# A change to a kernel

A Trainium2 kernel in Tile. Each change is traced through the code before it is run; then its result is given, and at the end why.

## The inputs

From the reference program:

~~~python
D_MODEL = 2048
BATCH = 1
SEQ = 512
DEPTH = 1
CHUNK = 64
N_BRANCH = 3
EPS = 1e-6
HG_DK = 128
HG_DV = 128
HG_WIDTH = D_MODEL // 2
HG_HEADS = HG_WIDTH // HG_DK
HG_VWIDTH = HG_HEADS * HG_DV
S5_WIDTH = D_MODEL // 2
S5_GROUP = 16
S5_GROUPS = S5_WIDTH // S5_GROUP
S5_STATE = 64
FOX_DH = 128
FOX_WIDTH = D_MODEL // 2
FOX_HEADS = FOX_WIDTH // FOX_DH
Q_BLOCK = 128
IN_SIZES = (HG_WIDTH, HG_WIDTH, HG_VWIDTH, HG_VWIDTH,
            S5_WIDTH, S5_WIDTH,
            FOX_WIDTH, FOX_WIDTH, FOX_WIDTH, FOX_HEADS, FOX_WIDTH,
            N_BRANCH * D_MODEL)
IN_WIDTH = sum(IN_SIZES)
kernel_name = 'hybrid_hgrn2_s5_fox_gated_merge'
_drawn_inputs = setup_inputs
def setup_inputs(seed: int = 0) -> dict:
    key = jax.random.key(seed)
    ks = jax.random.split(key, 24)
    f32 = jnp.float32
    nrm = lambda k, shape, s: jax.random.normal(k, shape, f32) * s
    n_idx = jnp.arange(S5_STATE, dtype=f32)
    return {
        'x': nrm(ks[0], (BATCH, SEQ, D_MODEL), 1.0),
        'norm_g': 1.0 + nrm(ks[1], (DEPTH, D_MODEL), 0.02),
        'w_in': nrm(ks[2], (DEPTH, D_MODEL, IN_WIDTH), D_MODEL ** -0.5),
        'b_gate': nrm(ks[3], (DEPTH, N_BRANCH * D_MODEL), 0.02),
        'fox_bf': jax.random.uniform(ks[4], (DEPTH, FOX_HEADS), f32, 1.0, 4.0),
        'hg_lb': nrm(ks[5], (DEPTH, HG_WIDTH), 0.1),
        'hg_norm_g': 1.0 + nrm(ks[6], (DEPTH, HG_VWIDTH), 0.02),
        's5_a_re': -0.5 + nrm(ks[7], (DEPTH, S5_GROUPS, S5_STATE), 0.01),
        's5_a_im': math.pi * n_idx + nrm(ks[8], (DEPTH, S5_GROUPS, S5_STATE), 0.01),
        's5_log_dt': jax.random.uniform(ks[9], (DEPTH, S5_GROUPS), f32, math.log(1e-3), math.log(1e-1)),
        's5_b_re': nrm(ks[10], (DEPTH, S5_GROUPS, S5_STATE, S5_GROUP), (2 * S5_GROUP) ** -0.5),
        's5_b_im': nrm(ks[11], (DEPTH, S5_GROUPS, S5_STATE, S5_GROUP), (2 * S5_GROUP) ** -0.5),
        's5_c_re': nrm(ks[12], (DEPTH, S5_GROUPS, S5_GROUP, S5_STATE), (2 * S5_STATE) ** -0.5),
        's5_c_im': nrm(ks[13], (DEPTH, S5_GROUPS, S5_GROUP, S5_STATE), (2 * S5_STATE) ** -0.5),
        's5_d': nrm(ks[14], (DEPTH, S5_WIDTH), 1.0),
        's5_w_glu': nrm(ks[15], (DEPTH, S5_WIDTH, 2 * S5_WIDTH), S5_WIDTH ** -0.5),
        'w_br_a': nrm(ks[16], (DEPTH, HG_VWIDTH, D_MODEL), HG_VWIDTH ** -0.5),
        'w_br_b': nrm(ks[17], (DEPTH, S5_WIDTH, D_MODEL), S5_WIDTH ** -0.5),
        'w_br_c': nrm(ks[18], (DEPTH, FOX_WIDTH, D_MODEL), FOX_WIDTH ** -0.5),
        'w_out': nrm(ks[19], (DEPTH, D_MODEL, D_MODEL), D_MODEL ** -0.5),
        'final_g': 1.0 + nrm(ks[20], (D_MODEL,), 0.02),
    }
def setup_inputs(seed=0):
    import zlib
    import numpy as np
    out = dict(_drawn_inputs(seed))
    spreads = {}
    factors = {'norm_g': 3.586,
     'b_gate': 8.0,
     'hg_norm_g': 24.294,
     's5_a_re': 64.0,
     's5_a_im': 64.0,
     's5_log_dt': 64.0,
     's5_b_re': 64.0,
     's5_b_im': 64.0,
     's5_c_re': 64.0,
     's5_c_im': 64.0,
     'final_g': 8.252}
    for name, (base, spread) in spreads.items():
        noise = np.random.default_rng([zlib.crc32(name.encode()), seed]).standard_normal(out[name].shape)
        drawn = base * np.exp(spread * noise) if base else spread * noise
        out[name] = __import__('jax').numpy.asarray(drawn.astype(out[name].dtype))
    for name, factor in factors.items():
        out[name] = (out[name] * factor).astype(out[name].dtype)
    return out
~~~

## The kernel

This version passes the check below. Parts that the changes do not touch are left out, as marked.

~~~python
import math
from contextlib import ExitStack
import concourse.bass as bass
import concourse.tile as tile
from concourse import mybir
from concourse._compat import with_exitstack
F32 = mybir.dt.float32
F32R = mybir.dt.float32r
BF16 = mybir.dt.bfloat16
I32 = mybir.dt.int32
U8 = mybir.dt.uint8
AF = mybir.ActivationFunctionType
ALU = mybir.AluOpType
MULT, ADD, SUB, MAX, MIN = ALU.mult, ALU.add, ALU.subtract, ALU.max, ALU.min
P = 128
T = 512
NT = T // P
D = 2048
KD = D // P
W = 1024
KW = W // P
H = 8
EPS = 1e-6
CHUNK = 64
NCH = T // CHUNK
K2, T2 = KD // 2, T // 2
LEVELS = (1, 2, 4, 8, 16, 32, 64)
NPAIR = 32
QP = 4
NQ = NPAIR // QP
L = 4
NC = T // L
AHEAD = 200
NEG = -1.0e30
MAGIC = 12582912.0
# ... lines 36 to 41 left out
PI_CLAMP = 3.1415925
GELU_S = math.sqrt(2.0 / math.pi)
@with_exitstack
def hybrid_kernel(ctx: ExitStack, tc: tile.TileContext, a: dict, out: bass.AP, dbg=None):
    nc = tc.nc
    V, S, G, TE = nc.vector, nc.scalar, nc.gpsimd, nc.tensor
    tt, ts, stt = V.tensor_tensor, V.tensor_scalar, V.scalar_tensor_tensor
    const = ctx.enter_context(tc.tile_pool(name="const", bufs=1))
    wp = ctx.enter_context(tc.tile_pool(name="wp", bufs=2))
    ps = ctx.enter_context(tc.tile_pool(name="ps", bufs=4, space=bass.MemoryType.PSUM))
    sm = ctx.enter_context(tc.tile_pool(name="sm", bufs=4, space=bass.MemoryType.PSUM))
    def acc(name):
        return ps.tile([P, 512], F32, tag="acc", name=name)
    def small(name):
        return sm.tile([P, 512], F32, tag="small", name=name)
    def load_const(key, shape, dt=F32, pool=const):
        t = pool.tile(shape, dt, name=key + "_t")
        nc.gpsimd.dma_start(t, a[key])
        return t
    early = {}
    def split(src, hi, lo):
        S.copy(hi, src)
        tt(lo, src, hi.bitcast(F32), SUB)
    def stream(key, g, k0, nk, n, dst=None):
        if (key, g, k0) in early:
            return early.pop((key, g, k0))
        with tc.high_priority(offset=AHEAD):
            raw = wp.tile([P, nk, n], F32, tag="wraw", name="wraw", bufs=3)
            nc.sync.dma_start(raw, a[key][g][:, k0 * n:(k0 + nk) * n].rearrange("p (k n) -> p k n", k=nk))
            if dst is None:
                hi = wp.tile([P, nk, n], F32R, tag="whi", name="whi", bufs=2)
                lo = wp.tile([P, nk, n], F32R, tag="wlo", name="wlo", bufs=2)
# ... lines 74 to 76 left out
        return hi, lo
    def mm3(o, wh, wl, mh, ml, first, last, swap=False):
        if swap:
            wh, wl, mh, ml = mh, ml, wh, wl
        for i, (l_, r_) in enumerate(((wh, mh), (wh, ml), (wl, mh))):
            TE.matmul(o, l_, r_, start=first and i == 0, stop=last and i == 2)
    def proj_cm(key, g, nk_all, mh, ml, mk=acc, n=256, order=None):
        step = 1024 // n
        outs = [mk(f"{key}{g}_{c}") for c in range(n // P)]
        order = order or range(0, nk_all, step)
        for k0 in order:
            hi, lo = stream(key, g, k0, step, n)
            for c, o in enumerate(outs):
                cs = slice(c * P, (c + 1) * P)
                for k in range(step):
                    mm3(o, hi[:, k, cs], lo[:, k, cs], mh(k0 + k), ml(k0 + k),
                        k0 == order[0] and k == 0, k0 == order[-1] and k == step - 1)
        return outs
    def proj_tm(key, g, nk_all, sh, sl, n, mk=acc, step=4):
        outs = [mk(f"{key}{g}_{t}") for t in range(NT)]
        for k0 in range(0, nk_all, step):
            hi, lo = stream(key, g, k0, step, n)
            for t, o in enumerate(outs):
                for k in range(step):
                    mm3(o[:, :n], hi[:, k, :], lo[:, k, :], sh(k0 + k, t), sl(k0 + k, t),
                        k0 + k == 0, k0 + k == nk_all - 1, swap=True)
        return outs
    def rsqrt(pool, o, x, n):
        r = pool.tile([P, n], F32, tag="rsq_r", name="rsq_r")
        t = pool.tile([P, n], F32, tag="rsq_t", name="rsq_t")
        S.activation(r, x, AF.Ln)
        S.activation(r, r, AF.Exp, scale=-0.5)
        tt(t, r, r, MULT)
        tt(t, t, x, MULT)
        ts(t, t, -0.5, 1.5, MULT, ADD)
        tt(o, r, t, MULT)
    def cmul(o_r, o_i, a_r, a_i, b_r, b_i, t1, t2):
        tt(t1, a_r, b_r, MULT)
        tt(t2, a_i, b_i, MULT)
        tt(o_r, t1, t2, SUB)
        tt(t1, a_r, b_i, MULT)
        tt(t2, a_i, b_r, MULT)
        tt(o_i, t1, t2, ADD)
    def use_ln_exp():
        tc.keep_in_program_order(S.preload_act_table_set("natural_log_exp_and_others"))
    ident = const.tile([P, P], F32, name="ident")
    nc.scalar.dma_start(ident, a["c_ident"])
    ones = const.tile([P, P], F32, name="ones")
    V.memset(ones, 1.0)
    use_ln_exp()
    L_, R_ = "left", "right"
    def pool(name, side):
        cm = tc.tile_pool(name=name, bufs=1, side=side)
        return cm.__enter__(), lambda: cm.__exit__(None, None, None)
    par = const.tile([P, 3, NPAIR], F32, name="par")
    nc.scalar.dma_start(par, a["s5_par"])
    dcol = const.tile([32, NPAIR], F32, name="dcol")
    nc.scalar.dma_start(dcol, a["s5_dskip"])
    bg = const.tile([P, 3, KD], F32, name="bg")
    nc.scalar.dma_start(bg, a["b_gate"])
    hp = ctx.enter_context(tc.tile_pool(name="hp", bufs=1))
    dp = ctx.enter_context(tc.tile_pool(name="dp", bufs=1, space=bass.MemoryType.DRAM))
    hT_hi = hp.tile([P, KD, T], F32R, tag="h0", name="hT_hi")
    hT_lo = hp.tile([P, KD, T], F32R, tag="h1", name="hT_lo")
    tf, end_tf = pool("tf", R_)
    T_hi = [tf.tile([P, K2, T2], F32R, name=f"T_hi{i}") for i in range(4)]
    T_lo = [tf.tile([P, K2, T2], F32R, name=f"T_lo{i}") for i in range(4)]
    xp, end_xp = pool("xp", R_)
    ng = const.tile([P, KD], F32, name="ng")
    xs = [xp.tile([P, D], F32, name=f"x{t}") for t in range(NT)]
    with tc.high_priority():
        for t in range(NT):
            nc.sync.dma_start(xs[t], a["x"][t * P:(t + 1) * P, :])
    nc.scalar.dma_start(ng, a["norm_g"])
    for t in range(NT):
        sq = T_lo[3].rearrange("p k t -> p (k t)")
        ss = xp.tile([P, 1], F32, name="ss", bufs=2)
        rs = xp.tile([P, 1], F32, name="rs", bufs=2)
        S.activation(sq, xs[t], AF.Square, accum_out=ss)
        ts(ss, ss, 1.0 / D, EPS, MULT, ADD)
        rsqrt(xp, rs, ss, 1)
        ts(xs[t], xs[t], rs, None, MULT)
    for k in (0, K2):
        raw = wp.tile([P, 4, 256], F32, tag="wraw", name="wraw", bufs=3)
        tc.keep_in_program_order(nc.sync.dma_start(
            raw, a["w_sg"][0][:, k * 256:(k + 4) * 256].rearrange("p (k n) -> p k n", k=4)))
        hi = wp.tile([P, 4, 256], F32R, tag="whi", name="whi", bufs=2)
        lo = wp.tile([P, 4, 256], F32R, tag="wlo", name="wlo", bufs=2)
        split(raw, hi, lo)
        early["w_sg", 0, k] = hi, lo
    for k0 in range(K2):
        hf = []
        for k in (k0, k0 + K2):
            pt = small("pt")
            for t in range(NT):
                TE.transpose(pt[:, t * P:(t + 1) * P], xs[t][:, k * P:(k + 1) * P], ident)
            hi = S.activation(hT_hi[:, k], pt, AF.Copy, scale=ng[:, k:k + 1])
            lo = stt(hT_lo[:, k], pt, ng[:, k:k + 1], hT_hi[:, k].bitcast(F32), MULT, SUB)
            if k == 0:
                tc.keep_in_program_order(hi)
                tc.keep_in_program_order(lo)
            f = xp.tile([P, T], F32, tag="hf", name="hf", bufs=2)
            S.activation(f, pt, AF.Copy, scale=ng[:, k:k + 1])
            hf.append(f)
        b11, b12, b21, b22 = (f[:, i * T2:(i + 1) * T2] for f in hf for i in range(2))
        t1, t2, t3, t4 = ts_ = [xp.tile([P, T2], F32, name=f"t{i}") for i in range(4)]
        for o, x, y in ((t1, b12, b11), (t3, b22, b12), (t2, b22, t1), (t4, t2, b21)):
            G.tensor_tensor(o, x, y, SUB)
        for i, t_ in enumerate(ts_):
            S.copy(T_hi[i][:, k0], t_)
            tt(T_lo[i][:, k0], t_, T_hi[i][:, k0].bitcast(F32), SUB)
    end_xp()
    ts(bg, bg, 0.5, None, MULT)
    def hh(k):
        return hT_hi[:, k, :]
    def hl(k):
        return hT_lo[:, k, :]
    def hth(k, t):
        return hT_hi[:, k, t * P:(t + 1) * P]
    def htl(k, t):
        return hT_lo[:, k, t * P:(t + 1) * P]
    kept = {}
    sw, end_sw = pool("sw", R_)
    def keep(key, g, t_):
        d = kept[key, g] = dp.tile([P, 2, T], F32, name=f"keep_{key}{g}")
        nc.scalar.dma_start(d.rearrange("p i t -> p (i t)"), t_)
    def fetch(pl, key, g, i=None, tag="kept", bufs=2):
        with tc.high_priority(offset=AHEAD):
            t_ = pl.tile([P, 2, T] if i is None else [P, T], F32, tag=tag, name=tag, bufs=bufs)
            nc.gpsimd.dma_start(t_, kept[key, g] if i is None else kept[key, g][:, i])
        return t_
    def silu2(key, g, z, o=None):
        o = o or sw.tile([P, 2, T], F32, tag="z", name="z", bufs=2)
        for c in range(2):
            th = sw.tile([P, T], F32, name="th")
            S.activation(th, z[c], AF.Tanh, scale=0.5)
            stt(o[:, c], th, 1.0, z[c], ADD, MULT)
        keep(key, g, o.rearrange("p c t -> p (c t)"))
    def gate(n, g, z):
        for c in range(2):
            d = 2 * g + c
            S.activation(z[:, c], z[:, c], AF.Tanh, scale=0.5, bias=bg[:, "abc".index(n), d:d + 1])
        keep("mg" + n, g, z.rearrange("p c t -> p (c t)"))
    count = {"form": 0, "prod": 0}
    def strassen(key, g, n=256, slots=False):
        def bh(j, l):
            ks, tl_ = slice(j * K2, (j + 1) * K2), slice(l * T2, (l + 1) * T2)
            return hT_hi[:, ks, tl_], hT_lo[:, ks, tl_]
        a_ = {}
        gt = G.tensor_tensor
        def raw(i, j):
            if j not in a_:
                a_[j] = t_ = sw.tile([P, K2 * 256], F32, name="raw", bufs=3)
                if n == 256:
                    nc.sync.dma_start(t_, a[key][g][:, j * K2 * 256:(j + 1) * K2 * 256])
                    t_ = t_.rearrange("p (k i n) -> p i k n", i=2, n=P)
                else:
                    t_ = t_.rearrange("p (i k n) -> p i k n", i=2, n=P)
                    for b in range(2):
                        nc.sync.dma_start(t_[:, b], a[key][2 * g + b][:, j * K2 * P:(j + 1) * K2 * P]
                                          .rearrange("p (k n) -> p k n", n=P))
                a_[j] = t_
            return a_[j][:, i]
        def sum_(n, x, y, op, o=None):
            a_[n] = wp.tile([P, K2, P], F32, tag="wraw", name=n, bufs=3) if o is None else o
            gt(a_[n], x, y, op)
        def form(n):
            if n == "s2":
                sum_("s1", raw(1, 0), raw(1, 1), ADD)
                sum_("s2", a_["s1"], raw(0, 0), SUB)
            elif n == "s3":
                sum_("s3", raw(0, 0), raw(1, 0), SUB)
            elif n == "s4":
                sum_("s4", raw(0, 1), a_["s2"], SUB, a_["s2"])
            src = raw(*n) if isinstance(n, tuple) else a_[n]
            pl = sw if count["form"] % 3 == 2 else wp
            count["form"] += 1
            nb = 1 if pl is sw else 2
            hi = pl.tile([P, K2, P], F32R, tag="whi", name="whi", bufs=nb)
            lo = pl.tile([P, K2, P], F32R, tag="wlo", name="wlo", bufs=nb)
            split(src, hi, lo)
            return hi, lo
        def prod(n, b):
            with tc.high_priority(offset=AHEAD):
                hi, lo = form(n)
            count["prod"] += 1
            o = (acc if count["prod"] % 2 else small)("r")[:, :T2]
            for k in range(K2):
                mm3(o, hi[:, k], lo[:, k], b[0][:, k], b[1][:, k], k == 0, k == K2 - 1)
            return o
        def tf_(i):
            return T_hi[i], T_lo[i]
        def half(nm):
            return sw.tile([P, T2], F32, tag=nm, name=nm)
        p1, u2, u3 = half("p1"), half("u2"), half("u3")
        o = sw.tile([P, 2, T], F32, tag="z", name="z", bufs=2)
        def end(i, l, x, y, op):
            if slots:
                d = o[:, i].rearrange("p (t c) -> p c t", t=L)[:, l * (NC // 2):(l + 1) * (NC // 2)]
                x, y = (v.rearrange("p (c t) -> p c t", t=L) for v in (x, y))
            else:
                d = o[:, i, l * T2:(l + 1) * T2]
            tt(d, x, y, op)
        S.copy(p1, prod((0, 0), bh(0, 0)))
        tt(u2, p1, prod("s2", tf_(1)), ADD)
        end(0, 0, p1, prod((0, 1), bh(1, 0)), ADD)
        tt(u3, u2, prod("s3", tf_(2)), ADD)
# ... lines 284 to 286 left out
        end(1, 1, u3, r, ADD)
        end(1, 0, u3, prod((1, 1), tf_(3)), SUB)
        end(0, 1, u4, prod("s4", bh(1, 1)), ADD)
        return o
    for g in range(KW // 2):
        if g < 3:
            silu2("sg", g, proj_cm("w_sg", g, KD, hh, hl, order=(0, 8, 4, 12)))
        else:
            z = strassen("w_sg", g)
            silu2("sg", g, [z[:, 0], z[:, 1]], z)
    for n in "cba":
        for g in range(KD // 2):
            gate(n, g, strassen("w_mg" + n, g))
    for key in ("hf", "hq", "hg", "fg", "su"):
        for g in range(KW // 2):
            z = strassen("w_" + key, g, 256 if key == "su" else P, slots=key == "su")
            if key in ("hg", "fg"):
                silu2(key, g, [z[:, 0], z[:, 1]], z)
            else:
                keep(key, g, z.rearrange("p c t -> p (c t)"))
    end_sw()
    end_tf()
    def s5_gen(sp, y_s):
        N = NPAIR
        def tl(nm, shape=None, **kw):
            return sp.tile(shape or [P, N], F32, name=nm, **kw)
        Z = [tl(f"Z{i}", [P, QP, L, 2, 16]) for i in range(2)]
        CA = [tl(f"CA{i}", [P, QP, L + 1, 2, 16]) for i in range(2)]
        TZ = tl("TZ", [P, QP, L, 32])
        EX = [tl(f"EX{i}", [P, QP, NC + 1]) for i in range(2)]
        for z in Z + CA + [TZ] + EX:
            G.memset(z, 0.0)
        ar, ai, ld = par[:, 0, :], par[:, 1, :], par[:, 2, :]
        n_, r_, p_, t_ = tl("n_"), tl("r_"), tl("p_"), tl("t_")
        k_ = sp.tile([P, N], I32, name="k_")
        def exp_exact(o, x):
            ts(r_, x, -300.0, 300.0, MAX, MIN)
            ts(n_, r_, LOG2E, MAGIC, MULT, ADD)
            ts(n_, n_, MAGIC, None, SUB)
            stt(r_, n_, -LN2_HI, r_, MULT, ADD)
            stt(r_, n_, -LN2_LO, r_, MULT, ADD)
            ts(p_, r_, 1.0 / 5040, None, MULT)
            for c in (720, 120, 24, 6, 2, 1):
                stt(p_, p_, 1.0 / c, r_, ADD, MULT)
            ts(p_, p_, 1.0, None, ADD)
            for i in range(2):
                ts(t_, n_, -126.0, 127.0, MAX, MIN)
                tt(n_, n_, t_, SUB)
                ts(k_, t_, 127.0, 8388608.0, ADD, MULT)
                tt(o if i else p_, p_, k_.bitcast(F32), MULT)
        dt_, mag, ang = tl("dt_"), tl("mag"), tl("ang")
        exp_exact(dt_, ld)
# ... lines 339 to 356 left out
        t1, t2 = tl("t1"), tl("t2")
# ... lines 358 to 377 left out
        NU = 7
        u_r, u_i = tl("u_r", [P, NU, N]), tl("u_i", [P, NU, N])
        w_r, w_i, v_r, v_i = tl("w_r"), tl("w_i"), tl("v_r"), tl("v_i")
        def unit(o_r, o_i, x_r, x_i):
            tt(t1, x_r, x_r, MULT)
            tt(t2, x_i, x_i, MULT)
            tt(t1, t1, t2, ADD)
            ts(t1, t1, -0.5, 1.5, MULT, ADD)
            tt(o_r, x_r, t1, MULT)
            tt(o_i, x_i, t1, MULT)
# ... lines 388 to 395 left out
        def su(q):
            U = tl("U", [P, QP, NC], bufs=2)
            z = kept["su", q // 2][:, q % 2].rearrange("(j r) (t c) -> t r j c", j=QP, t=L)
            for t in range(L):
                nc.gpsimd.dma_start(U[32 * (L - 1 - t):32 * (L - t)], z[t])
            return U
        def out_(q, ga):
            pt = small("s5yt")
            for t in range(L):
                TE.transpose(pt[:, t * P:(t + 1) * P], ga[:, t * P:(t + 1) * P], ident)
            S.activation(y_s[:, q].rearrange("p (c t) -> p t c", t=L),
                         pt.rearrange("p (t c) -> p t c", t=L), AF.Copy, scale=0.5)
        TA, TB = tl("TA", [P, QP, NC]), tl("TB", [P, QP, NC])
        def tables(q):
# ... lines 410 to 438 left out
            PH = [tl(f"PH{i}", [P, QP, NC]) for i in range(2)]
# ... lines 440 to 453 left out
        def matrices(q):
            js = slice(q * QP, (q + 1) * QP)
            VIN = [tl(f"VIN{i}", [P, QP, P]) for i in range(2)]
# ... lines 457 to 477 left out
        for q in range(NQ + 1):
# ... lines 479 to 485 left out
            VIN = matrices(q)
# ... lines 487 to 493 left out
            WV = [tl(f"WV{i}", [P, QP, NC]) for i in range(2)]
# ... lines 495 to 520 left out
    def fox_gen(fp, c_s):
        tri = load_const("c_tri", [P, P], pool=fp)
        cmask = load_const("c_cmask", [P, P], pool=fp)
        cmask_bf = fp.tile([P, P], BF16, name="cmask_bf")
        ident_bf = fp.tile([P, P], BF16, name="ident_bf")
        V.tensor_copy(cmask_bf, cmask)
        V.tensor_copy(ident_bf, ident)
        bf = fp.tile([P, H], F32, name="bf")
        nc.gpsimd.dma_start(bf, a["fox_bf"].partition_broadcast(P))
        scale = float(P) ** -0.5
        def values(p):
            v_ps = proj_tm("w_fv", p, KD, hth, htl, 258)
            v_s = fp.tile([P, NT, 256], F32, name="v_s", bufs=2)
            fx = fp.tile([P, NT, 2], F32, name="fx")
# ... lines 535 to 537 left out
            ls, z, z2, pl = (fp.tile([P, NT, 2], F32, name=n, bufs=2) for n in ("ls", "lz", "lz2", "lp"))
# ... lines 539 to 550 left out
            lsp = fp.tile([P, NT, 2], F32, name="lsp", bufs=2)
# ... lines 552 to 556 left out
        def queries(h):
            q_ps, = proj_cm("w_fq", h, KD, hh, hl, n=P)
            q_s = fp.tile([P, T], F32, name="q_s", bufs=2)
            S.activation(q_s, q_ps, AF.Copy, scale=scale)
            return q_s
        def keys(h):
            k_ps, = proj_cm("w_fk", h, KD, hh, hl, n=P)
            k_s = fp.tile([P, T], F32, name="k_s", bufs=2)
            S.copy(k_s, k_ps)
            return k_s
# ... lines 567 to 572 left out
        for h in range(H):
# ... lines 574 to 576 left out
            if i == 0:
# ... lines 578 to 581 left out
                ct = fp.tile([P, NT, 2], F32, name="ct")
                V.tensor_copy(ct, pc[:, 0:8].rearrange("p (t h) -> p t h", h=2))
            dg = fp.tile([P, NT, P], F32, name="dg")
# ... lines 585 to 587 left out
            pr = [fp.tile([P, (t + 1) * P], F32, name=f"pr{t}") for t in range(NT)]
            mx = fp.tile([P, NT], F32, name="mx")
            sums = fp.tile([P, NT], F32, name="sums")
# ... lines 591 to 613 left out
            PT = [fp.tile([P, T - j * P], F32, name=f"PT{j}") for j in range(NT)]
# ... lines 615 to 628 left out
    def hgrn_gen(gp, a_s):
        reset = load_const("c_reset", [P, T], pool=gp)
        lm = gp.tile([P, len(LEVELS), P], U8, name="lm")
        for n0 in (0, 4):
            n = min(4, len(LEVELS) - n0)
            lmf = gp.tile([P, T], F32, tag="X", name="lmf", bufs=3)
# ... lines 635 to 638 left out
        lb, tmp, a_lb, l1m, dlm = (gp.tile([P, H], F32, name=n) for n in ("lb", "lbt", "a_lb", "l1m", "dlm"))
# ... lines 640 to 649 left out
        S.activation(l1m, lb, AF.Ln, scale=-1.0, bias=1.0)
        tt(dlm, l1m, a_lb, SUB)
        def t5(nm, **kw):
            return gp.tile([P, T], F32, tag=nm, name=nm, **kw)
        def decays(h):
# ... lines 655 to 668 left out
            F = t5("F", bufs=2)
            V.tensor_tensor_scan(F, reset, ls, 0.0, MULT, ADD)
            return k, F
        ts(hng, hng, 0.5, None, MULT)
        def queries(h):
            return fetch(gp, "hq", h // 2, h % 2, tag="q")
        def gates(h):
            return fetch(gp, "hg", h // 2, h % 2, tag="gs")
        nxt = decays(0), queries(0), gates(0)
        for h in range(H):
# ... lines 679 to 682 left out
            more = h + 1 < H
            if more:
                kF = decays(h + 1)
            ST = gp.tile([P, NT, P], F32, name="ST", bufs=2)
            pd = small("hpd")
            for t in range(NT):
                sl = slice(t * P, (t + 1) * P)
                TE.matmul(pd[:, sl], k[:, sl], q[:, sl], start=True, stop=True)
            tt(ST, pd.rearrange("p (t s) -> p t s", t=NT),
               ident.unsqueeze(1).to_broadcast([P, NT, P]), MULT)
            def level(n, X):
                pl = small("hpl")
                for t in range(NT):
                    sl = slice(t * P, (t + 1) * P)
                    TE.matmul(pl[:, sl], X[:, sl], X[:, sl], start=True, stop=True)
                V.copy_predicated(ST, lm[:, n, :].unsqueeze(1).to_broadcast([P, NT, P]),
                                  pl.rearrange("p (t s) -> p t s", t=NT))
            for n, b in enumerate(LEVELS[:-1]):
                nb = T // (2 * b)
                X, E = t5("X", bufs=3), t5("E", bufs=2)
                v = lambda t_: t_.rearrange("p (n h b) -> p n h b", h=2, b=b)
                Fv, Xv, Ev = v(F), v(X), v(E)
                mid = Fv[:, :, 0, b - 1:b].to_broadcast([P, nb, b])
                tt(Ev[:, :, 0], mid, Fv[:, :, 0], SUB)
                tt(Ev[:, :, 1], Fv[:, :, 1], mid, SUB)
                S.activation(E, E, AF.Exp)
                tt(Xv[:, :, 0], Ev[:, :, 0], v(k)[:, :, 0], MULT)
                tt(Xv[:, :, 1], Ev[:, :, 1], v(q)[:, :, 1], MULT)
                level(n, X)
                if n == 2 and more:
                    q_ = queries(h + 1)
            if more:
                g_ = gates(h + 1)
            yield
            c3 = lambda t_: t_.rearrange("p (c s) -> p c s", s=CHUNK)
            F3 = c3(F)
            eL = gp.tile([P, NCH, 1], F32, name="eL")
            S.activation(eL, F3[:, :, CHUNK - 1:], AF.Exp)
            Kd, Qd, X = t5("X", bufs=3), t5("X", bufs=3), t5("E", bufs=2)
            tt(c3(Kd), F3[:, :, CHUNK - 1:].to_broadcast([P, NCH, CHUNK]), F3, SUB)
            S.activation(Kd, Kd, AF.Exp)
            S.activation(Qd, F, AF.Exp)
            tt(Kd, Kd, k, MULT)
            tt(Qd, Qd, q, MULT)
            v = lambda t_: t_.rearrange("p (n h s) -> p n h s", h=2, s=CHUNK)
            V.tensor_copy(v(X)[:, :, 0], v(Kd)[:, :, 0])
            V.tensor_copy(v(X)[:, :, 1], v(Qd)[:, :, 1])
# ... lines 730 to 733 left out
            for c, o in ((3, 2), (7, 6)):
                ts(Q3[:, c], Q3[:, c], eL[:, o], None, MULT)
            po = small("hpo")
            for j in (0, 2):
                TE.matmul(po[:, j * P:(j + 1) * P], Kd[:, j * P:(j + 1) * P],
                          Qd[:, (j + 1) * P:(j + 2) * P], start=True, stop=True)
            S1 = gp.tile([P, 2, P], F32, name="S1")
            S.copy(S1, po.rearrange("p (n h s) -> p n h s", h=2, s=P)[:, :, 0])
            ee = gp.tile([P, 2, 1], F32, name="ee")
            tt(ee[:, 0], eL[:, 2], eL[:, 3], MULT)
            tt(ee[:, 1], eL[:, 4], eL[:, 5], MULT)
            KQ = t5("X", bufs=3)
# ... lines 746 to 753 left out
            for j in range(2):
                TE.matmul(p2[:, j * 256:(j + 1) * 256], K2[:, j * P:(j + 1) * P], Q2, start=True, stop=True)
            S2 = gp.tile([P, 2, 2, P], F32, name="S2")
            S.copy(S2, p2.rearrange("p (j i s) -> p j i s", j=2, i=2))
            def blk(s_, t):
                if t == s_:
                    return ST[:, t]
                if t == s_ + 1 and s_ != 1:
                    return S1[:, s_ // 2]
                return S2[:, s_, t - 2]
            pout = small("hpout")
            for t in range(NT):
                for s_ in range(t + 1):
                    TE.matmul(pout[:, t * P:(t + 1) * P], blk(s_, t), v_s[:, s_, i * P:(i + 1) * P],
                              start=s_ == 0, stop=s_ == t)
            if more:
                nxt = kF, q_, g_
            sq, o_s = t5("E", bufs=2), t5("E", bufs=2)
            ss = gp.tile([P, NT], F32, name="oss")
            rs = gp.tile([P, NT], F32, name="ors")
            for t in range(NT):
                sl = slice(t * P, (t + 1) * P)
                S.activation(sq[:, sl], pout[:, sl], AF.Square, accum_out=ss[:, t:t + 1])
            ts(ss, ss, 1.0 / P, EPS, MULT, ADD)
            rsqrt(gp, rs, ss, NT)
            tt(o_s.rearrange("p (t s) -> p t s", t=NT), pout.rearrange("p (t s) -> p t s", t=NT),
               rs.unsqueeze(2).to_broadcast([P, NT, P]), MULT)
            pt = small("hpt")
            for t in range(NT):
                sl = slice(t * P, (t + 1) * P)
                TE.transpose(pt[:, sl], o_s[:, sl], ident)
            stt(a_s[:, h], pt, hng[:, hc], gs, MULT, MULT)
            yield
    cy, end_cy = pool("cy", L_)
    c_s = cy.tile([P, KW, T], F32, tag="s0", name="c_s")
    y_s = cy.tile([P, KW, T], F32, tag="s1", name="y_s")
    def hgrn_values(p):
        v_ps = proj_tm("w_hi", p, KD, hth, htl, 256)
        v_s = wp.tile([P, NT, 256], F32, tag="wraw", name="hv", bufs=3)
        for t in range(NT):
            S.copy(v_s[:, t], v_ps[t][:, 0:256])
        keep("hi", p, v_s.rearrange("p t n -> p (t n)"))
    fp, end_fp = pool("fox", L_)
    sp, end_sp = pool("s5", R_)
    s5, fox = s5_gen(sp, y_s), fox_gen(fp, c_s)
    for o in "fsfsf" + "fsffsffsfs" * H:
        next(s5 if o == "s" else fox, None)
    for g in (fox, s5):
        for _ in g:
            pass
    end_sp()
    end_fp()
    def split_branch(o, src):
        for k in range(KW):
            split(src[:, k], o[:, 0, k], o[:, 1, k])
        return lambda k: o[:, 0, k], lambda k: o[:, 1, k]
    def branch():
        return hp.tile([P, 2, KW, T], F32R, tag="h0", name="branch")
    def merge(pl, key, bh, bl, first=False):
        for g in range(KD // 2):
            th = fetch(pl, "mg" + key, g)
            b_ps = proj_cm("w_br" + key, g, KW, bh, bl)
            for c in range(2):
                d = 2 * g + c
                stt(th[:, c], th[:, c], 1.0, b_ps[c], ADD, MULT)
                if first:
                    S.activation(mer[:, d], th[:, c], AF.Copy, scale=0.5)
                else:
                    stt(mer[:, d], th[:, c], 0.5, mer[:, d], MULT, ADD)
            yield
    def glu_and_merges(pl):
        yield from merge(pl, "c", *split_branch(branch(), c_s), first=True)
        yh, yl = split_branch(branch(), y_s)
        b_s = cy.tile([P, KW, T], F32, tag="s1", name="b_s")
        for g in range(KW // 2):
            p2 = fetch(pl, "sg", g)
            z1 = proj_cm("w_glu1", g, KW, yh, yl)
            yield
            z2 = proj_cm("w_glu2", g, KW, yh, yl)
            for c in range(2):
                th = pl.tile([P, T], F32, tag="th", name="th", bufs=2)
                S.activation(th, z2[c], AF.Tanh, scale=0.5)
                stt(th, th, 1.0, z1[c], ADD, MULT)
                stt(b_s[:, 2 * g + c], th, 0.25, p2[:, c], MULT, MULT)
            yield
        yield from merge(pl, "b", *split_branch(branch(), b_s))
    mer = hp.tile([P, KD, T], F32, tag="h1", name="mer")
    kp, end_kp = pool("kp", R_)
    gp, end_gp = pool("hg", R_)
    rest = glu_and_merges(kp)
    next(rest)
    a_s = cy.tile([P, KW, T], F32, tag="s0", name="a_s")
    hgrn = hgrn_gen(gp, a_s)
    for o in "grgrr" * H:
        next(hgrn if o == "g" else rest, None)
    end_gp()
    for _ in rest:
        pass
    end_kp()
    lp, end_lp = pool("lp", R_)
    m_lo = lp.tile([P, KD, T], F32R, name="m_lo")
    br, end_br = pool("br", R_)
    for _ in merge(br, "a", *split_branch(br.tile([P, 2, KW, T], F32R, name="branch_a"), a_s)):
        pass
    end_br()
    m_hi = hp.tile([P, KD, T], F32R, tag="h0", name="m_hi")
    for k in range(KD):
        split(mer[:, k], m_hi[:, k], m_lo[:, k])
    end_cy()
    op, end_op = pool("op", R_)
    fg = op.tile([P, D], F32, name="fg")
    nc.gpsimd.dma_start(fg, a["final_g"].partition_broadcast(P))
    xo = [op.tile([P, D], F32, name=f"xo{t}") for t in range(NT)]
    for t in range(NT):
        nc.gpsimd.dma_start(xo[t], a["x"][t * P:(t + 1) * P, :])
    use_ln_exp()
    mh = lambda k, t: m_hi[:, k, t * P:(t + 1) * P]
    ml = lambda k, t: m_lo[:, k, t * P:(t + 1) * P]
    NG = D // 512
    ss = [op.tile([P, NG], F32, name=f"ss{t}") for t in range(NT)]
    def finish(t, g, o_ps):
        sl = slice(g * 512, (g + 1) * 512)
        sq = op.tile([P, 512], F32, name="sq", bufs=2)
        tt(xo[t][:, sl], o_ps, xo[t][:, sl], ADD)
        S.activation(sq, xo[t][:, sl], AF.Square, accum_out=ss[t][:, g:g + 1])
    for g in range(NG - 1):
        o_ps = proj_tm("w_out", g, KD, mh, ml, 512, step=2, mk=acc if g % 2 else small)
        for t in range(NT):
            finish(t, g, o_ps[t])
    wl, end_wl = pool("wl", L_)
    wl_hi = hp.tile([P, KD, 512], F32R, tag="h1", name="wl_hi")
    wl_lo = wl.tile([P, KD, 512], F32R, name="wl_lo")
    for k in range(0, KD, 2):
        stream("w_out", NG - 1, k, 2, 512, dst=(wl_hi[:, k:k + 2], wl_lo[:, k:k + 2]))
    for t in range(NT):
        o_ps = acc(f"o_last{t}")
        for k in range(KD):
            mm3(o_ps, wl_hi[:, k], wl_lo[:, k], mh(k, t), ml(k, t), k == 0, k == KD - 1, swap=True)
        finish(t, NG - 1, o_ps)
        s1 = op.tile([P, 1], F32, name="s1", bufs=2)
        rs = op.tile([P, 1], F32, name="rs", bufs=2)
        tt(ss[t][:, 0:2], ss[t][:, 0:2], ss[t][:, 2:4], ADD)
        tt(s1, ss[t][:, 0:1], ss[t][:, 1:2], ADD)
        ts(s1, s1, 1.0 / D, EPS, MULT, ADD)
        rsqrt(op, rs, s1, 1)
        for i in range(2):
            sl = slice(i * (D // 2), (i + 1) * (D // 2))
            stt(xo[t][:, sl], xo[t][:, sl], rs, fg[:, sl], MULT, MULT)
            (nc.scalar if i else nc.sync).dma_start(out[t * P:(t + 1) * P, sl], xo[t][:, sl])
    end_wl()
    end_op()
    end_lp()
_COLS = {}
_off = 0
for _n, _w in (("hq", 1024), ("hf", 1024), ("hi", 1024), ("hg", 1024), ("su", 1024), ("sg", 1024),
               ("fq", 1024), ("fk", 1024), ("fv", 1024), ("ff", 8), ("fg", 1024),
               ("mga", 2048), ("mgb", 2048), ("mgc", 2048)):
    _COLS[_n] = (_off, _w)
    _off += _w
def _layout(inp):
    import numpy as np
    def f(n):
        return np.asarray(inp[n])
    def blocks(w, n):
        k, m = w.shape
        return np.ascontiguousarray(w.reshape(k // P, P, m // n, n).transpose(2, 1, 0, 3).reshape(m // n, P, -1))
    w_in = f("w_in")[0]
    def cols(n):
        o, w = _COLS[n]
        return w_in[:, o:o + w]
    r = {}
    r["x"] = f("x")[0]
    r["norm_g"] = f("norm_g")[0].reshape(KD, P).T
    r["final_g"] = f("final_g")
    r["fox_bf"] = f("fox_bf")[0]
    r["b_gate"] = f("b_gate")[0].reshape(3, KD, P).transpose(2, 0, 1)
    r["hg_lb"] = f("hg_lb")[0].reshape(H, P).T
    r["hg_norm_g"] = f("hg_norm_g")[0].reshape(H, P).T
# ... lines 932 to 944 left out
    def gp(v):
        return v.reshape(NPAIR, 2, 64).transpose(1, 2, 0).reshape(P, NPAIR)
# ... lines 947 to 961 left out
def kernel(**inputs):
# ... lines 963 to 967 left out
    args = {k[3:]: nc.dram_tensor(k, v.shape, mybir.dt.from_np(v.dtype), kind="ExternalInput").ap()
            for k, v in arrays.items()}
    out = nc.dram_tensor("out_0", (T, D), F32, kind="ExternalOutput").ap()
# ... lines 971 to 975 left out
~~~

## The check

Each version is built for the chip and then run in the instruction-level simulator with its race detector on. The run must end, and the outputs must be finite and agree with the reference within bounds. A version can fail by a data race, a semaphore race, a deadlock, NaN or inf, wrong values, a read of memory that it has not written, or a refusal by the build. The simulator fills memory that was never written with NaN and refuses most reads of bytes that still belong to an earlier tile. Tile gives a tile its slot at its first write; tiles of one tag take their slots in the order in which the code first writes them, while other ready work may be reordered; a deadlock over slots is found when the kernel is built.

## Change 1, to the kernel above

~~~diff
--- before.py
+++ after.py
@@ -133,7 +133,6 @@
     dcol = const.tile([32, NPAIR], F32, name="dcol")
     nc.scalar.dma_start(dcol, a["s5_dskip"])
     bg = const.tile([P, 3, KD], F32, name="bg")
-    nc.scalar.dma_start(bg, a["b_gate"])
     hp = ctx.enter_context(tc.tile_pool(name="hp", bufs=1))
     dp = ctx.enter_context(tc.tile_pool(name="dp", bufs=1, space=bass.MemoryType.DRAM))
     hT_hi = hp.tile([P, KD, T], F32R, tag="h0", name="hT_hi")
@@ -143,50 +142,55 @@
     T_lo = [tf.tile([P, K2, T2], F32R, name=f"T_lo{i}") for i in range(4)]
     xp, end_xp = pool("xp", R_)
     ng = const.tile([P, KD], F32, name="ng")
-    xs = [xp.tile([P, D], F32, name=f"x{t}") for t in range(NT)]
+    xs = xp.tile([P, NT, D], F32, name="xs")
     with tc.high_priority():
         for t in range(NT):
-            nc.sync.dma_start(xs[t], a["x"][t * P:(t + 1) * P, :])
+            nc.sync.dma_start(xs[:, t], a["x"][t * P:(t + 1) * P, :])
     nc.scalar.dma_start(ng, a["norm_g"])
     for t in range(NT):
-        sq = T_lo[3].rearrange("p k t -> p (k t)")
-        ss = xp.tile([P, 1], F32, name="ss", bufs=2)
-        rs = xp.tile([P, 1], F32, name="rs", bufs=2)
-        S.activation(sq, xs[t], AF.Square, accum_out=ss)
+        sq = T_lo[t].rearrange("p k t -> p (k t)")
+        ss = xp.tile([P, 1], F32, name="ss", bufs=NT)
+        rs = xp.tile([P, 1], F32, name="rs", bufs=NT)
+        S.activation(sq, xs[:, t], AF.Square, accum_out=ss)
         ts(ss, ss, 1.0 / D, EPS, MULT, ADD)
         rsqrt(xp, rs, ss, 1)
-        ts(xs[t], xs[t], rs, None, MULT)
+        for q in range(4):
+            sl = slice(q * 512, (q + 1) * 512)
+            last = ts(xs[:, t, sl], xs[:, t, sl], rs, None, MULT)
+    tc.keep_in_program_order(last)
     for k in (0, K2):
         raw = wp.tile([P, 4, 256], F32, tag="wraw", name="wraw", bufs=3)
         tc.keep_in_program_order(nc.sync.dma_start(
             raw, a["w_sg"][0][:, k * 256:(k + 4) * 256].rearrange("p (k n) -> p k n", k=4)))
         hi = wp.tile([P, 4, 256], F32R, tag="whi", name="whi", bufs=2)
         lo = wp.tile([P, 4, 256], F32R, tag="wlo", name="wlo", bufs=2)
-        split(raw, hi, lo)
+        tc.keep_in_program_order(S.copy(hi, raw))
+        tc.keep_in_program_order(tt(lo, raw, hi.bitcast(F32), SUB))
         early["w_sg", 0, k] = hi, lo
-    for k0 in range(K2):
-        hf = []
-        for k in (k0, k0 + K2):
-            pt = small("pt")
-            for t in range(NT):
-                TE.transpose(pt[:, t * P:(t + 1) * P], xs[t][:, k * P:(k + 1) * P], ident)
-            hi = S.activation(hT_hi[:, k], pt, AF.Copy, scale=ng[:, k:k + 1])
-            lo = stt(hT_lo[:, k], pt, ng[:, k:k + 1], hT_hi[:, k].bitcast(F32), MULT, SUB)
-            if k == 0:
-                tc.keep_in_program_order(hi)
-                tc.keep_in_program_order(lo)
-            f = xp.tile([P, T], F32, tag="hf", name="hf", bufs=2)
-            S.activation(f, pt, AF.Copy, scale=ng[:, k:k + 1])
-            hf.append(f)
-        b11, b12, b21, b22 = (f[:, i * T2:(i + 1) * T2] for f in hf for i in range(2))
-        t1, t2, t3, t4 = ts_ = [xp.tile([P, T2], F32, name=f"t{i}") for i in range(4)]
-        for o, x, y in ((t1, b12, b11), (t3, b22, b12), (t2, b22, t1), (t4, t2, b21)):
-            G.tensor_tensor(o, x, y, SUB)
-        for i, t_ in enumerate(ts_):
-            S.copy(T_hi[i][:, k0], t_)
-            tt(T_lo[i][:, k0], t_, T_hi[i][:, k0].bitcast(F32), SUB)
-    end_xp()
-    ts(bg, bg, 0.5, None, MULT)
+    def b_half(k, l):
+        return xs[:, 2 * l:2 * l + 2, k * P:(k + 1) * P]
+    for k in [k0 + d for k0 in (0, 4) for d in (*range(4), *range(K2, K2 + 4))]:
+        pt = small("pt")
+        for t in range(NT):
+            TE.transpose(pt[:, t * P:(t + 1) * P], xs[:, t, k * P:(k + 1) * P], ident)
+        hi = S.activation(hT_hi[:, k], pt, AF.Copy, scale=ng[:, k:k + 1])
+        lo = stt(hT_lo[:, k], pt, ng[:, k:k + 1], hT_hi[:, k].bitcast(F32), MULT, SUB)
+        if k == 0:
+            tc.keep_in_program_order(hi)
+            tc.keep_in_program_order(lo)
+        S.activation(xs[:, :, k * P:(k + 1) * P], pt.rearrange("p (t n) -> p t n", t=NT), AF.Copy,
+                     scale=ng[:, k:k + 1])
+    def h_sums():
+        tp = lambda v: v.rearrange("p (l n) -> p l n", l=2)
+        for k in range(K2):
+            b11, b12, b21, b22 = (b_half(k + K2 * j, l) for j in range(2) for l in range(2))
+            t1, t2, t3, t4 = ts_ = [xp.tile([P, T2], F32, name=f"t{i}") for i in range(4)]
+            for o, x, y in ((t1, b12, b11), (t3, b22, b12), (t2, b22, tp(t1)), (t4, tp(t2), b21)):
+                G.tensor_tensor(tp(o), x, y, SUB)
+            for i, t_ in enumerate(ts_):
+                S.copy(T_hi[i][:, k], t_)
+                tt(T_lo[i][:, k], t_, T_hi[i][:, k].bitcast(F32), SUB)
+    nc.scalar.dma_start(bg, a["b_gate"])
     def hh(k):
         return hT_hi[:, k, :]
     def hl(k):
@@ -196,7 +200,6 @@
     def htl(k, t):
         return hT_lo[:, k, t * P:(t + 1) * P]
     kept = {}
-    sw, end_sw = pool("sw", R_)
     def keep(key, g, t_):
         d = kept[key, g] = dp.tile([P, 2, T], F32, name=f"keep_{key}{g}")
         nc.scalar.dma_start(d.rearrange("p i t -> p (i t)"), t_)
@@ -205,10 +208,9 @@
             t_ = pl.tile([P, 2, T] if i is None else [P, T], F32, tag=tag, name=tag, bufs=bufs)
             nc.gpsimd.dma_start(t_, kept[key, g] if i is None else kept[key, g][:, i])
         return t_
-    def silu2(key, g, z, o=None):
-        o = o or sw.tile([P, 2, T], F32, tag="z", name="z", bufs=2)
+    def silu2(key, g, z, o):
         for c in range(2):
-            th = sw.tile([P, T], F32, name="th")
+            th = gw.tile([P, T], F32, name="th")
             S.activation(th, z[c], AF.Tanh, scale=0.5)
             stt(o[:, c], th, 1.0, z[c], ADD, MULT)
         keep(key, g, o.rearrange("p c t -> p (c t)"))
@@ -217,6 +219,15 @@
             d = 2 * g + c
             S.activation(z[:, c], z[:, c], AF.Tanh, scale=0.5, bias=bg[:, "abc".index(n), d:d + 1])
         keep("mg" + n, g, z.rearrange("p c t -> p (c t)"))
+    gw, end_gw = pool("gw", L_)
+    for g in range(3):
+        z = gw.tile([P, 2, T], F32, tag="z", name="z", bufs=2)
+        silu2("sg", g, proj_cm("w_sg", g, KD, hh, hl, order=(0, 8, 4, 12)), z)
+        if g == 0:
+            h_sums()
+    end_xp()
+    ts(bg, bg, 0.5, None, MULT)
+    sw, end_sw = pool("sw", R_)
     count = {"form": 0, "prod": 0}
     def strassen(key, g, n=256, slots=False):
         def bh(j, l):
@@ -269,7 +280,7 @@
         def half(nm):
             return sw.tile([P, T2], F32, tag=nm, name=nm)
         p1, u2, u3 = half("p1"), half("u2"), half("u3")
-        o = sw.tile([P, 2, T], F32, tag="z", name="z", bufs=2)
+        o = gw.tile([P, 2, T], F32, tag="z", name="z", bufs=2)
         def end(i, l, x, y, op):
             if slots:
                 d = o[:, i].rearrange("p (t c) -> p c t", t=L)[:, l * (NC // 2):(l + 1) * (NC // 2)]
@@ -288,12 +299,8 @@
         end(1, 0, u3, prod((1, 1), tf_(3)), SUB)
         end(0, 1, u4, prod("s4", bh(1, 1)), ADD)
         return o
-    for g in range(KW // 2):
-        if g < 3:
-            silu2("sg", g, proj_cm("w_sg", g, KD, hh, hl, order=(0, 8, 4, 12)))
-        else:
-            z = strassen("w_sg", g)
-            silu2("sg", g, [z[:, 0], z[:, 1]], z)
+    z = strassen("w_sg", 3)
+    silu2("sg", 3, [z[:, 0], z[:, 1]], z)
     for n in "cba":
         for g in range(KD // 2):
             gate(n, g, strassen("w_mg" + n, g))
@@ -306,6 +313,7 @@
                 keep(key, g, z.rearrange("p c t -> p (c t)"))
     end_sw()
     end_tf()
+    end_gw()
     def s5_gen(sp, y_s):
         N = NPAIR
         def tl(nm, shape=None, **kw):
@@ -709,8 +717,10 @@
                 tt(Xv[:, :, 0], Ev[:, :, 0], v(k)[:, :, 0], MULT)
                 tt(Xv[:, :, 1], Ev[:, :, 1], v(q)[:, :, 1], MULT)
                 level(n, X)
-                if n == 2 and more:
-                    q_ = queries(h + 1)
+                if n == 2:
+                    if more:
+                        q_ = queries(h + 1)
+                    yield
             if more:
                 g_ = gates(h + 1)
             yield
@@ -778,6 +788,7 @@
             rsqrt(gp, rs, ss, NT)
             tt(o_s.rearrange("p (t s) -> p t s", t=NT), pout.rearrange("p (t s) -> p t s", t=NT),
                rs.unsqueeze(2).to_broadcast([P, NT, P]), MULT)
+            yield
             pt = small("hpt")
             for t in range(NT):
                 sl = slice(t * P, (t + 1) * P)
@@ -796,13 +807,11 @@
     fp, end_fp = pool("fox", L_)
     sp, end_sp = pool("s5", R_)
     s5, fox = s5_gen(sp, y_s), fox_gen(fp, c_s)
-    for o in "fsfsf" + "fsffsffsfs" * H:
+    for o in "fssfssfs" + "fsffsffsfs" * (H - 1):
         next(s5 if o == "s" else fox, None)
-    for g in (fox, s5):
-        for _ in g:
-            pass
+    for _ in s5:
+        pass
     end_sp()
-    end_fp()
     def split_branch(o, src):
         for k in range(KW):
             split(src[:, k], o[:, 0, k], o[:, 1, k])
@@ -815,14 +824,11 @@
             b_ps = proj_cm("w_br" + key, g, KW, bh, bl)
             for c in range(2):
                 d = 2 * g + c
-                stt(th[:, c], th[:, c], 1.0, b_ps[c], ADD, MULT)
-                if first:
-                    S.activation(mer[:, d], th[:, c], AF.Copy, scale=0.5)
-                else:
-                    stt(mer[:, d], th[:, c], 0.5, mer[:, d], MULT, ADD)
+                stt(mer[:, d] if first else th[:, c], th[:, c], 1.0, b_ps[c], ADD, MULT)
+                if not first:
+                    tt(mer[:, d], th[:, c], mer[:, d], ADD)
             yield
     def glu_and_merges(pl):
-        yield from merge(pl, "c", *split_branch(branch(), c_s), first=True)
         yh, yl = split_branch(branch(), y_s)
         b_s = cy.tile([P, KW, T], F32, tag="s1", name="b_s")
         for g in range(KW // 2):
@@ -836,15 +842,18 @@
                 stt(th, th, 1.0, z1[c], ADD, MULT)
                 stt(b_s[:, 2 * g + c], th, 0.25, p2[:, c], MULT, MULT)
             yield
+        yield from merge(pl, "c", *split_branch(branch(), c_s), first=True)
         yield from merge(pl, "b", *split_branch(branch(), b_s))
     mer = hp.tile([P, KD, T], F32, tag="h1", name="mer")
     kp, end_kp = pool("kp", R_)
+    rest = glu_and_merges(kp)
+    for o in "rfrfrf":
+        next(fox if o == "f" else rest)
+    end_fp()
     gp, end_gp = pool("hg", R_)
-    rest = glu_and_merges(kp)
-    next(rest)
-    a_s = cy.tile([P, KW, T], F32, tag="s0", name="a_s")
+    a_s = cy.tile([P, KW, T], F32, tag="s2", name="a_s")
     hgrn = hgrn_gen(gp, a_s)
-    for o in "grgrr" * H:
+    for o in "grgrgr" * H:
         next(hgrn if o == "g" else rest, None)
     end_gp()
     for _ in rest:
@@ -874,8 +883,9 @@
     def finish(t, g, o_ps):
         sl = slice(g * 512, (g + 1) * 512)
         sq = op.tile([P, 512], F32, name="sq", bufs=2)
-        tt(xo[t][:, sl], o_ps, xo[t][:, sl], ADD)
+        stt(xo[t][:, sl], o_ps, 0.5, xo[t][:, sl], MULT, ADD)
         S.activation(sq, xo[t][:, sl], AF.Square, accum_out=ss[t][:, g:g + 1])
+        tt(xo[t][:, sl], xo[t][:, sl], fg[:, sl], MULT)
     for g in range(NG - 1):
         o_ps = proj_tm("w_out", g, KD, mh, ml, 512, step=2, mk=acc if g % 2 else small)
         for t in range(NT):
@@ -896,10 +906,13 @@
         tt(s1, ss[t][:, 0:1], ss[t][:, 1:2], ADD)
         ts(s1, s1, 1.0 / D, EPS, MULT, ADD)
         rsqrt(op, rs, s1, 1)
-        for i in range(2):
-            sl = slice(i * (D // 2), (i + 1) * (D // 2))
-            stt(xo[t][:, sl], xo[t][:, sl], rs, fg[:, sl], MULT, MULT)
-            (nc.scalar if i else nc.sync).dma_start(out[t * P:(t + 1) * P, sl], xo[t][:, sl])
+        for i in range(4):
+            sl = slice(i * 512, (i + 1) * 512)
+            if i % 2:
+                S.activation(xo[t][:, sl], xo[t][:, sl], AF.Copy, scale=rs)
+            else:
+                ts(xo[t][:, sl], xo[t][:, sl], rs, None, MULT)
+            (nc.scalar if i % 2 else nc.sync).dma_start(out[t * P:(t + 1) * P, sl], xo[t][:, sl])
     end_wl()
     end_op()
     end_lp()
~~~

### Trace

**Step 1. The diff in order.**
- `b_gate` load moves after the transpose loop.
- The four `x{t}` tiles become one `xs` [P, 4, 2048] in `xp`. `sq` uses `T_lo[t]`, and `ss`/`rs` get four slots. The row scaling is cut into four column pieces, and several instructions are kept in program order.
- The transpose loop writes scaled h back into `xs`. `h_sums()` forms T_hi/T_lo after the first `sg` group.
- New left pool `gw` holds tags `z` and `th`. `sw` opens later, after `end_xp()`.
- `sg` groups 0 to 2 are traced earlier, and group 3 stays with `strassen`.
- `hgrn_gen` gains a yield at `n == 2` and one before `pt = small("hpt")`.
- The fox/s5 schedule changes, and fox is finished by `"rfrfrf"` instead of a drain.
- `merge` drops its 0.5. Branch c moves behind the glu. `a_s` takes tag `s2`. The hgrn schedule becomes `"grgrgr" * H`.
- `finish` applies 0.5 and `fg`. The final scaling is by `rs` alone, in four pieces on two engines.

**Step 2. Does `bg` reach its readers in order?** The load writes `bg`, then `ts(bg, bg, 0.5, ...)` comes after `end_xp()`, then `gate` reads it. Tile tracks the chain, so the move is harmless.

**Step 3. In-place `xs`.** For k = 0 the four transposes read `xs[:, t, 0:128]` into `pt`. Two readers make hT_hi/hT_lo, and the last ScalarE write covers `xs[:, :, 0:128]`. For k = 8 the columns are 1024:1152. The list is 0..3, 8..11, 4..7, 12..15, which is all 16 with no column shared. `b_half(k, l)` takes row tiles 2l and 2l+1, [P, 2, 128], matching `tp(t1)` of 256 columns. b11, b12, b21, b22 come from j outer, l inner, as the old unpacking did. GpSimd touches SBUF only. `T_lo[t]` as the square's scratch is 8·256 = 2048 fp32, equal to D, and is overwritten later by `h_sums`. Values hold.

**Step 4. Space while `xp` and `gw` coexist.** Per partition:
- const: 512 + 512 + 384 + 128 + 192 + 64 = 1792 bytes.
- wp: 3·4096 + 4·4096 = 28672.
- hp: 65536.
- gw: 2·4096 + 2048 = 10240.
- tf: 8·8192 = 65536.
- xp: 32768 + 4·1024 = 36864, plus about ten tiny slots (`ss`, `rs`, `rsq_r`, `rsq_t`), under 1 KiB even with padding.

The sum is 208640, plus under 1024. The Trainium skill's SBUF page gives about 208 KiB usable, so it fits by roughly 3 KiB or more. Later `sw` holds 24576 + 8192 plus its half tiles, 35 KiB, in `xp`'s place. Its `z` and `th` merely moved to `gw`, so that total is near the old one.

**Step 5. Early weights.** `whi`/`wlo` have two slots, both taken by `early` for k = 0 and 8. `proj_cm("w_sg", 0, ..., order=(0, 8, 4, 12))` pops those first, so slots free before k0 = 4 needs one. `h_sums` takes no `wp` tile. No cycle appears.

**Step 6. `merge` and the 0.5.** First branch: mer = (tanh + 1)·b. Others: th = (tanh + 1)·b, then mer += th. Every branch is now twice its old value, branch a included because it goes through the same `merge`. `stt(xo, o_ps, 0.5, xo, MULT, ADD)` restores the factor before the residual. The square reads `xo` before `tt(xo, xo, fg, MULT)`, so the norm statistic excludes `fg`, as it should. Final values are xo·fg·rs. `rs` [P, 1] is legal as a scale operand on both engines, and the two engines write disjoint 512-column pieces.

**Step 7. Fox past the first `rest` step.** The first r calls `split_branch(branch(), y_s)`, and `branch()` has tag `h0`, the slot of `hT_hi`. Would a later fox step still read `hT_hi`? Fox gets 3 + 6·7 = 45 steps, then 3 more. Its yields and the calls of `values`, `queries` and `keys` lie in the omitted part of `fox_gen`, so this cannot be settled. `mer` (tag `h1`) is first written in merge c, after eight glu steps, well past the third r. For c_s, whether 48 steps finish head 7 likewise rests on omitted lines.

**Step 8. Slot of `a_s`.** The old order reused `s0` once c_s had been split. Merge c now comes after the glu, while hgrn is running, so c_s must outlive the start of `a_s`. Tag `s2` provides a separate 16384-byte slot. `b_s` on `s1` follows the split of y_s. No slot wait closes on itself.

**Step 9. Does the new hgrn schedule reach head 7?** The yields of one head in the new code:
1. inside the level loop, `if n == 2: ... yield`. LEVELS[:-1] has six entries, so this fires once.
2. the retained `yield` after `g_ = gates(h + 1)`.
3. the new `yield` after `o_s` is formed.
4. the retained `yield` after `stt(a_s[:, h], pt, hng[:, hc], gs, MULT, MULT)`, untouched by any hunk.

That is four per head, 32 in all. Old count check: two per head, and `"grgrr"` has two g's, 16 in all, consistent with the passing code. The new string `"grgrgr"` has three g's, so 3·8 = 24 calls of `next(hgrn)`. An omitted yield in the generator could only raise the need.

**Step 10. Hand run of those 24 calls.** Calls 1 to 4 finish head 0, with `a_s[:, 0]` written by call 4. Calls 5 to 8 finish head 1. Calls 13 to 16 finish head 3. Calls 21 to 24 finish head 5 and stop at its end yield. Heads 6 and 7 need calls 25 to 32. Is there a drain? After the loop come `end_gp()` and then `for _ in rest: pass`. That drains `rest` only, and `hgrn` is never advanced again. `kF`, `q_` and `g_` prepared for head 6 are left unused, which by itself breaks nothing.

**Step 11. Who reads the gap?** `merge(br, "a", *split_branch(br.tile(...), a_s))` runs `for k in range(KW): split(src[:, k], ...)` with KW = 8. At k = 6, `S.copy(hi, src)` reads `a_s[:, 6]`, 512 fp32 per partition, and k = 7 reads the next 512. The only writer of `a_s` is the `stt` at index h, which reached h = 0..5. Could another tile have left valid data under that name? No: `s2` belongs to `a_s` alone, and whatever occupied those bytes before belonged to other pools. The reads find either NaN fill or an earlier tile's bytes, and neither is a write of `a_s`.

**Step 12. Weighing.** The missing heads are fixed by Python tracing, so the fault occurs on every schedule. The hidden fox steps remain only a possibility. Wrong values or NaN in the output would follow from the same read, but the read itself comes first. The forecast is a refused read of the unwritten `a_s[:, 6]` when branch a is split.

Verdict before the run: it reads memory that it has not written, or goes out of bounds (chance of passing: 4 in 100).

### Result

The version was refused by the build.

~~~text
ValueError: Not enough space for pool "s5" with 47.6875 kb per partition, max_allocated=0 in MemoryType.SB. There was 31.90625 kb per partition left
  Pool allocated at kernel.py:130
  line 985, in kernel: hybrid_kernel(tc, args, out)
~~~

## Trying a fix

Pool "s5" asks for 47.6875 kb and finds 31.90625 kb. The line `a_s = cy.tile([P, KW, T], F32, tag="s2", name="a_s")` sets it off: tag `s2` adds 16 kb to `cy`, a pool already open beside fox and s5. Without it 47.90625 kb would be left, enough. A repair must give `a_s` tag `s0` again, and then its first write, in hgrn's fourth call, waits for the split of `c_s`, in `rest`'s ninth. A separate later pool would press on "hg", whose size rests on left-out lines; rescheduling needs no space. Hidden behind it, steps 9 to 11 hold: hgrn needs 32 calls and gets 24. Fox lost its drain likewise, and likely needs none; it gets one before `end_fp()`.

~~~diff
--- before.py
+++ after.py
@@ -849,10 +849,12 @@
     rest = glu_and_merges(kp)
     for o in "rfrfrf":
-        next(fox if o == "f" else rest)
+        next(fox if o == "f" else rest, None)
+    for _ in fox:
+        pass
     end_fp()
     gp, end_gp = pool("hg", R_)
-    a_s = cy.tile([P, KW, T], F32, tag="s2", name="a_s")
+    a_s = cy.tile([P, KW, T], F32, tag="s0", name="a_s")
     hgrn = hgrn_gen(gp, a_s)
-    for o in "grgrgr" * H:
+    for o in "grrgrrgrr" + "grggrg" * H:
         next(hgrn if o == "g" else rest, None)
     end_gp()
~~~

`cy` returns to 32 kb, so s5 fits with 0.21875 kb over. Three early `rest` steps plus six in the prefix reach the split of `c_s` after only three hgrn calls, so the fourth may take `s0`. Hgrn then gets 3 + 32 calls against 32 yields, and spare calls return None. Remaining risks are left-out fox lines that read `hT_hi` after `branch()` takes `h0`, and a slot cycle from the new interleaving. Chance of passing: 80 in 100.

The patched version passed the check.

The run confirms that the space suffices and that the new calls finish the heads; the patched version was not run on a chip. It cures both faults and gives up the pairing of `"grgrgr" * H`. "A repair must give `a_s` tag `s0` again" is too strong: a pool opened after `end_sp()` also frees the space. That it would press on "hg", and that fox likely needs no drain, are guesses at left-out lines. No run tested the fox drain alone.

## Why change 1 failed

Pools open together must fit in one partition, each counted with all its tags. `cy` has one buffer per tag and is sized for every tag as long as it is open, even for a tile written much later. The message shows the limit enforced; that `s2` causes the growth follows from the code. Before the change `a_s` shared `s0` with `c_s` and cost nothing extra.

For the hidden fault, a generator does only what its calls reach, and a tile part whose writer is never traced stays unwritten. Two yields per head and two calls per head protected it before.

On a chip. The build refuses this version, so no program exists and nothing reaches a chip.

The trace in hindsight. Step 8 went wrong: "Tag `s2` provides a separate 16384-byte slot." It tested lifetime only and assumed that the slot costs nothing until `a_s` is written. Step 4 summed only the moment when `xp` and `gw` coexist; no step summed `cy`, `fox` and `s5`.

The printed tiles alone show the overflow. In KiB, const 1.75, `wp` about 28.2, `hp` 64, `cy` 48, printed `fox` tiles about 30 and printed `s5` tiles about 38.5 give about 210.5, above the skill's roughly 208.

Step 4 also missed that `w_fv` streams with n = 258, so each of the seven `wp` slots needs 4128 bytes, 224 more in all; its conclusion survives.

Steps 9 to 11 hold by the printed code. The refusal masked that fault, so no run shows it alone; the patched version does not have it, since hgrn gets 35 calls. The forecast in step 12 named it as the first failure, but a build that runs out of space never reaches the read.

To carry over. When a tile moves from a shared tag to a tag of its own in a long-lived pool, add its slot to every moment that pool is open, and sum the moment with the largest neighbouring pools, even if the tile is written much later.
